# A change to a kernel

A Trainium2 kernel in raw Bass. Each change is traced through the code before it is run; then its result is given, and at the end why.

## The inputs

From the reference program:

~~~python
D_MODEL = 1024
BATCH = 1
SEQ = 512
DEPTH = 2
N_MIXERS = 3
BLOCK = 128
ROPE_THETA = 500000.0
ROPE_FRAC = 4
EPS = 1e-6
NEG_INF = -1e30
A_HEADS = 8
A_QK_DIM = 128
A_ROPE_DIM = A_QK_DIM // ROPE_FRAC
A_NOPE_DIM = A_QK_DIM - A_ROPE_DIM
A_V_DIM = 128
A_KV_RANK = 256
IDX_HEADS = 16
IDX_DIM = 64
TOPK_MAX = 256
B_HEADS = 16
B_KV_HEADS = 4
B_HEAD_DIM = 64
B_WINDOW = 128
C_HEADS = 8
C_HEAD_DIM = 128
C_BRANCHES = ((128, 1), (512, 4), (2048, 16))
MEM_LEN = 256
MEM_HEADS = 4
MEM_HEAD_DIM = 64
MEM_WIDTH = MEM_HEADS * MEM_HEAD_DIM
D_FF = 2816
CONV_WIDTH = 3
MIX_WIDTH = 1024
OUT_IN = MIX_WIDTH + MEM_WIDTH
A_SPLITS = (A_HEADS * A_QK_DIM, A_KV_RANK, A_ROPE_DIM, IDX_HEADS * IDX_DIM, IDX_DIM, IDX_HEADS, MEM_WIDTH)
B_SPLITS = (B_HEADS * B_HEAD_DIM, B_KV_HEADS * B_HEAD_DIM, B_KV_HEADS * B_HEAD_DIM, MEM_WIDTH)
C_SPLITS = (C_HEADS * C_HEAD_DIM, C_HEADS * C_HEAD_DIM, C_HEADS * C_HEAD_DIM, MEM_WIDTH)
N_A = len(range(0, DEPTH, N_MIXERS))
EXPAND = 2
def setup_inputs(seed=0):
    out = dict(first_inputs(seed))
    for name, value in second_inputs(seed + 1).items():
        if name != "x":
            out[name + "_2"] = value
    return out
def setup_inputs(seed=0):
    import zlib
    import numpy as np
    out = dict(_drawn_inputs(seed))
    spreads = {}
    factors = {'g_mem': 8.0,
     'a_kv_norm': 6.797,
     'b_sinks': 5.94,
     'f_conv_b': 2.875,
     'a_norm_2': 5.295,
     'kv_norm_2': 64.0,
     'cmp_pos_k_2': 58.858,
     'cmp_pos_v_2': 30.176,
     'b_norm_2': 64.0,
     'final_norm_2': 29.799,
     'g_ffn': 3.87}
    for name, (base, spread) in spreads.items():
        noise = np.random.default_rng([zlib.crc32(name.encode()), seed]).standard_normal(out[name].shape)
        drawn = base * np.exp(spread * noise) if base else spread * noise
        out[name] = __import__('jax').numpy.asarray(drawn.astype(out[name].dtype))
    for name, factor in factors.items():
        out[name] = (out[name] * factor).astype(out[name].dtype)
    return out
~~~

## The kernel

This version passes the check below. Parts that the changes do not touch are left out, as marked.

~~~python
import concourse.bass as bass
from concourse import mybir
from contextlib import ExitStack
P = 128
S = 512
D = 1024
DT = D // P
NB = S // P
CB = 8
CW = CB * P
MEM = 256
FT = 2816 // P
CT = 2048 // P
DOWN_CHUNKS = -(-FT // CB)
OT = 10
OUT_CHUNKS = DT * OT // CB
EPS = 1e-6
NEG = -1e30
TAKEN = -3e38
TOPK = 128
NCMP = 32
FPAD = 544
TWO_PI = 6.283185307179586
PI_HI = 6.28125
PI_LO = TWO_PI - PI_HI
# ... lines 26 to 45 stand in the diff
for _name, _count in ROPES:
    RP[_name] = _t
    _t += _count
# ... lines 49 to 53 left out
BEHIND = {"affn": "aout", "bmix": "down0", "bffn": "bout", "final1": "down1", "kv2": "cout",
# ... lines 55 to 59 left out
USED = {name: sum(dict(NORMS)[n] for n in QUEUE[:k]) for k, name in enumerate(QUEUE)}
SBASE = [sum(k for n, k in NORMS[:q] if n not in PLAIN) for q in range(len(NORMS) + 1)]
HFBASE = {"ckv": 0}
# ... lines 63 to 69 stand in the diff
    _t += _count
POOL_CHUNKS = {"mem": (CH["mem"], CH["aq"] + 2), "aq": (CH["aq"] + 2, CH["aout"] + 2), "bq": (CH["bq"] + 2, CH["bout"] + 2)}
# ... lines 72 to 74 left out
        self.name, self.tiles, self.chunks, self.dv, self.scale = name, tiles, chunks, dv, scale
# ... lines 76 to 87 left out
        hh, b, _ = self.units[u]
        return b * (P // self.dv) + hh
    def keys(self, j):
        _, b, branch = self.units[j]
# ... lines 92 to 98 left out
        self.name, self.tiles, self.dv, self.scale, self.m, self.out0 = name, tiles, 64, 64.0 ** -0.5, 8, 0
# ... lines 100 to 105 left out
        branch, b = self.steps[k]
# ... lines 107 to 112 left out
        here = {bank for bank, _ in self.turned_columns(s)}
# ... lines 114 to 118 left out
    pair = [(hh, b) for hh in range(2) for b in range(NB)]
# ... lines 120 to 127 left out
    made["nq"] = Sweep("nq", 8, tile, done)
# ... lines 129 to 134 left out
VC, NVEC = {}, 0
for _name, _count in VECS:
# ... lines 137 to 140 left out
for _name, _count in CONSTS:
# ... lines 142 to 144 left out
SHUF64 = [(i + 8) % 16 if i < 16 else i for i in range(32)]
class At:
    def __init__(self, base, i=0, per=0):
        assert per % 2 == 0
        self.v = base + i * per if per else base
        self.par = base % 2
        self.half = base // 2 + i * (per // 2) if per else base // 2
        self.args = (base, i, per)
    def __add__(self, k):
        return At(self.args[0] + k, *self.args[1:])
class Links:
    def __init__(self, eng, sem):
        self.eng, self.sem, self.n, self.shift = eng, sem, 0, 0
# ... lines 158 to 166 left out
        self.shift, self.at = i * per, self.n
# ... lines 168 to 170 left out
def build(nc, wstream, xin, memin, posin, vecin, cstin, tab2in, out):
    f32, f32r, i32 = mybir.dt.float32, mybir.dt.float32r, mybir.dt.int32
    ALU, ACT = mybir.AluOpType, mybir.ActivationFunctionType
    ds = bass.ds
    place = [-(-nc.sbuf_base // 32) * 32]
    def put(name, cols, dt=f32, at=None):
        if at is None:
            at, place[0] = place[0], place[0] + -(-4 * cols // 32) * 32
            assert place[0] <= nc.sbuf_top, (name, place[0] - nc.sbuf_top)
        return nc.alloc_sbuf_tensor_at(name, [P, cols], dt, offset=at)
# ... lines 181 to 191 stand in the diff
    s_sb, p_sb, pT = put("s_sb", 2 * S, at=sc0), put("p_sb", 2 * S, at=sc0 + 4 * KB), put("pT", 2 * S, at=sc0 + 8 * KB)
    o_sb, qraw, rtmp = put("o_sb", S, at=sc0 + 12 * KB), put("qraw", S, at=sc0 + 14 * KB), put("rtmp", S, at=sc0 + 16 * KB)
    qs, qn = put("qs", 2 * S, at=sc0 + 18 * KB), put("qn", 2 * S, at=sc0 + 22 * KB)
    vraw, ysb = put("vraw", S, at=sc0 + 26 * KB), put("ysb", S, at=sc0 + 28 * KB)
    om = put("om", S, at=sc0 + 26 * KB)
    ktmp = put("ktmp", 2 * S, at=sc0 + 4 * KB)
# ... lines 198 to 203 left out
    kvf = put("kvf", 2 * S, at=sc0 + 24 * KB)
    g0 = place[0]
    half = FT * S * 4
    place[0] += 2 * half
    g1 = g0 + half
    tab64, fac_mem = put("tab64", 2 * S), put("fac_mem", MEM)
# ... lines 210 to 217 left out
    widx = put("widx", NB * 16)
# ... lines 219 to 232 left out
    b_k, b_v = put("b_k", 8 * S, at=g0 + 20 * KB), put("b_v", NB * 256, at=g0 + 36 * KB)
    fold = [put("fold_k", 4 * FPAD, at=g0), put("fold_v", 4 * FPAD, at=g0 + 16 * FPAD)]
    win = put("win", 2 * CW, at=sc0 + 16 * KB)
# ... lines 236 to 241 stand in the diff
    gate = put("gate", NB * 48, at=g1 + 34 * KB)
    hidx, hidt = put("hidx", 2 * P, at=g1 + 36 * KB), put("hidt", 2 * P, at=g1 + 37 * KB)
    hidf = [put("hidf_k", 2 * P, at=g1 + 38 * KB), put("hidf_v", 2 * P, at=g1 + 43 * KB)]
    hid_hi, hid_lo = put("hid_hi", 4 * P, f32r, at=g1 + 39 * KB), put("hid_lo", 4 * P, f32r, at=g1 + 41 * KB)
    zsil = put("zsil", 8 * S, at=g1)
# ... lines 247 to 252 left out
    def V(name, k=0):
        return vec[:, VC[name] + k:VC[name] + k + 1]
# ... lines 255 to 263 left out
    MX, NEGM = range(2)
    def of_pass(tile, g, r, n=1):
        return tile[:, (g % 2) * 8 + r:(g % 2) * 8 + r + n]
    with ExitStack() as ctx:
        def sem(name):
            return ctx.enter_context(nc.semaphore(name))
        def bank(name):
            return ctx.enter_context(nc.psum_tensor(name, [P, 512], f32))
        pj = [bank("pj0"), bank("pj1")]
        ps = [bank("ps0"), bank("ps1")]
        pt = [bank("pt0"), bank("pt1")]
        po = [bank("po0"), bank("po1")]
# ... lines 276 to 281 left out
        chunk_used = sem("chunk_used")
        pj_free = [sem("pj_free0"), sem("pj_free1")]
# ... lines 284 to 290 left out
        kv_scaled, silu_ready, rck_ready, folded = (
            sem("kv_scaled"), sem("silu_ready"), sem("rck_ready"), sem("folded"))
# ... lines 293 to 303 left out
        step_copied, step_valued = sem("step_copied"), sem("step_valued")
        om_ready = sem("om_ready")
# ... lines 306 to 312 stand in the diff
        hid_x, hid_th, hid_f, hid_turned, hid_hi_ready, hid_ready = (
            sem(n) for n in ("hid_x", "hid_th", "hid_f", "hid_turned", "hid_hi_ready", "hid_ready"))
        gate_done = sem("gate_done")
# ... lines 316 to 323 left out
        def all_normed(eng, name):
            for m in (-2, -1):
                eng.wait_ge(*normed(name, dict(NORMS)[name] + m))
        @block.sync
        def _(sp):
# ... lines 329 to 339 left out
            with sp.Fori(1, NCHUNKS // 2) as i:
                for par in range(2):
                    c = At(par, i, 2)
                    sp.wait_ge(lo_ready, c.v + 1)
                    sp.dma_start(raw[:, par * CW:(par + 1) * CW],
                                 wstream[ds(c.v, 1), :, :].rearrange("a p c -> p (a c)")).then_inc(chunk_loaded[par], 16)
# ... lines 346 to 350 left out
        NORM = {
            "mem": (memT, MEM, "g_mem", 0, memn_hi, memn_lo), "amix": (xT, S, "g_mix", 0, h_hi, h_lo),
            "ckv": (ckv, S, "a_kv_norm", 0, c_hi, c_lo), "affn": (xT, S, "g_ffn", 0, h_hi, h_lo),
            "bmix": (xT, S, "g_mix", DT, h_hi, h_lo), "bffn": (xT, S, "g_ffn", DT, h_hi, h_lo),
# ... lines 355 to 361 stand in the diff
            eng.sem_inc(settled, 1)
        def chunks_of(j):
            def last(m):
# ... lines 365 to 400 left out
        NSA = ATT["nq"]
# ... lines 402 to 448 left out
            def split_lo(c):
                pool.wait_ge(hi_ready, c.v + 1)
                pool.wait_ge(lo_ready, c.v + 2)
                here = slice(c.par * CW, (c.par + 1) * CW)
                nc.gpsimd.tensor_tensor(w_lo[:, here], raw[:, here], w_hi[:, here].bitcast(f32),
                                        ALU.subtract).then_inc(lo_ready, 1)
# ... lines 455 to 489 left out
        def _(act):
            act.sem_inc(sq_used, 2)
            def split_hi(c):
                if isinstance(c.v, int) and c.v >= NCHUNKS:
                    return
                act.wait_ge(chunk_loaded[c.par], c.half * 16 + 16)
                act.wait_ge(chunk_used, c.v + 1)
                nc.scalar.activation(w_hi[:, c.par * CW:(c.par + 1) * CW], raw[:, c.par * CW:(c.par + 1) * CW],
                                     ACT.Copy).then_inc(hi_ready, 1)
# ... lines 499 to 509 left out
            def gained(name, i, j):
                src, n, gain, first, hi, _ = NORM[name]
                m = i * 2 + j
                scale = gg[:, sl(m, 1)] if name == "conv" else vec[:, sl(m + VC[gain] + first, 1)]
                settle(act)
                nc.scalar.activation(hi[:, sl(m * n, n)], src[:, sl(m * n, n)], ACT.Copy,
                                     scale=scale).then_inc(hhi_ready, 1)
# ... lines 517 to 528 left out
            def turn(t, c, number, dst, src, n=S, func=ACT.Copy, scale=1.0, taken=False):
                if not taken:
                    take(vraw[:, 0:n], t, c, n)
                act.wait_ge(v_turned, number + 1)
                return nc.scalar.activation(dst, src, func, scale=scale)
            def bank3(number, lo, n):
                return pt[number % 2][:, :].rearrange("p (b c) -> p b c", b=NB)[:, :, lo:lo + n]
# ... lines 536 to 811 left out
            with act.Fori(0, CT) as i:
# ... lines 813 to 817 left out
                act.wait_ge(pj_free[t.par], (t + 2).half + 2)
                nc.scalar.activation(fd[:, :], zr[:, :], ACT.Silu).then_inc(silu_ready, 1)
                split_hi(c + 5)
                act.wait_ge(pj_free[(t + 3).par], (t + 3).half + 2)
                settle(act)
                nc.scalar.activation(G_hi[:, ds(i * S, S)], fg[:, :], ACT.Copy).then_inc(g_hi_ready, 1)
# ... lines 824 to 827 left out
            def window_hi(k):
                which, part = pieces[k]
# ... lines 830 to 835 stand in the diff
                split_hi(c + 2)
                act.wait_ge(kv_scaled, k + 1)
                here = slice(t.par * S, t.par * S + S)
                for g in range(2):
                    at, rows = (2 * pair + g) * FPAD, slice(g * 64, g * 64 + 64)
# ... lines 841 to 866 stand in the diff
                        rows = slice(b * NCMP, (b + 1) * NCMP)
# ... lines 868 to 900 stand in the diff
        def _(dve):
            link = Links(dve, dve_step)
            for b in range(2):
                dve.sem_inc(pj_free[b], 1)
# ... lines 905 to 907 left out
            dve.sem_inc(roped, 1)
# ... lines 909 to 911 left out
            def split_lo(c):
                if isinstance(c.v, int) and c.v >= NCHUNKS:
                    return
                dve.wait_ge(hi_ready, c.v + 1)
                here = slice(c.par * CW, (c.par + 1) * CW)
                nc.vector.tensor_tensor(w_lo[:, here], raw[:, here], w_hi[:, here].bitcast(f32),
                                        ALU.subtract).then_inc(lo_ready, 1)
            def complete(c):
                dve.wait_ge(chunk_used, c.v + 3)
            def means(name):
                k = dict(NORMS)[name]
                blocks = NORM[name][1] // P
                if name in BEHIND:
                    dve.wait_ge(rest_used, list(BEHIND).index(name) + 1)
# ... lines 926 to 944 left out
            def lowest(name, m, j):
                src, n, gain, first, hi, lo = NORM[name]
                s = SBASE[NQ[name]] + m
                dve.wait_ge(hhi_ready, s + 1)
                scale = gg[:, sl(m, 1)] if name == "conv" else vec[:, sl(m + VC[gain] + first, 1)]
                here = sl(m * n, n)
                settle(dve)
                nc.vector.scalar_tensor_tensor(out=lo[:, here], in0=src[:, here], scalar=scale,
                                               in1=hi[:, here].bitcast(f32), op0=ALU.mult,
                                               op1=ALU.subtract).then_inc(h_ready[j], 1)
            def have_factor(name):
                dve.wait_ge(fac_ready, SPREADS.index(name) + 1)
            def scaled(name, dst, t, n=S):
                nc.vector.tensor_tensor(dst, pj[t.par][:, 0:n], fac[name][:, 0:n], ALU.mult).then_inc(pj_free[t.par], 1)
# ... lines 959 to 975 left out
            def apply(name):
# ... lines 977 to 982 left out
                dve.wait_ge(factor_ready, STATS.index(name) + 1)
# ... lines 984 to 1003 left out
                    if m:
                        low(m - 1)
# ... lines 1006 to 1025 stand in the diff
                if ph.name in ("amem", "bmem"):
                    return
                t = query_at(ph, i, j)[1]
                par = j % 2
                dst, src = qs[:, par * S:(par + 1) * S], qn[:, par * S:(par + 1) * S]
                tab, mask = {"aq": (tab128, SHUF128), "bq": (tab_b, SHUF64), "nq": (tab64, SHUF64)}[ph.name]
                if half == 0:
                    rope_start(dst, src, tab, mask, t)
                else:
                    rope_end(dst, tab).then_inc(roped, 1)
            def take_query(ph, i, j):
                c, t = query_at(ph, i, j)
                dve.wait_ge(chunk_used, c.v + 3)
# ... lines 1039 to 1158 left out
            def sweep_pass(t, p):
# ... lines 1160 to 1163 left out
                dst = om if p else o_sb
                part = nc.vector.tensor_tensor(dst[:, :].rearrange("p (r c) -> p r c", r=8),
                                               po[(t * 3 + p) % 2][:, :].rearrange("p (r c) -> p r c", r=8),
                                               c.unsqueeze(2).broadcast_to([P, 8, 64]), ALU.mult)
                if p:
                    part.then_inc(om_ready, 1)
                    dve.wait_ge(om_ready, t * 2 + p)
                    part = nc.vector.tensor_tensor(o_sb[:, :], o_sb[:, :], om[:, :], ALU.add)
                part.then_inc(o_scaled, 1)
# ... lines 1173 to 1177 left out
            def gated_lo(t):
                here = slice(t * S, (t + 1) * S)
                dve.wait_ge(out_hi, NSA.first_tile + t + 1)
# ... lines 1181 to 1187 stand in the diff
                take_query(NSA, 0, 1)
                split_lo(At(CH["nq"] + 2))
# ... lines 1190 to 1328 left out
                last = nc.vector.tensor_scalar(kidx[:, hh * S:(hh + 1) * S], ktmp[:, S:2 * S], V("half", hh), None,
                                               ALU.mult)
# ... lines 1331 to 1394 left out
            dve.wait_ge(rs_ready, STATS.index("ckv") + 1)
# ... lines 1396 to 1411 left out
            dve.wait_ge(rs_ready, STATS.index("bmix") + 1)
# ... lines 1413 to 1416 left out
            for k in range(4):
                c, t = At(CH["bfront"] + k), At(TL["bfront"] + k)
# ... lines 1419 to 1425 stand in the diff
                        dve.wait_ge(v_turned, TN["bv"] + 1)
                    scaled("bmix", vraw[:, :], t)
# ... lines 1428 to 1432 left out
            def convolved(i, o, first=False):
                for e in range(2):
# ... lines 1435 to 1439 left out
                    dve.wait_ge(pj_free[t.par], t.half + 2)
                    complete(c + 1)
                    nc.vector.tensor_tensor(fb[:, :], fa[:, :], pj[(t + 1).par][:, :],
                                            ALU.mult).then_inc(pj_free[(t + 1).par], 1)
                    if first and e == 0:
                        two_factors()
                    dve.wait_ge(pj_free[(t + 1).par], (t + 1).half + 2)
# ... lines 1447 to 1480 left out
            def take_kv(k):
                c, t = At(CH["cmp_kv"] + k), At(TL["cmp_kv"] + k)
                complete(c)
                if k >= 2:
                    dve.wait_ge(folded, k - 1)
                here = slice(t.par * S, t.par * S + S)
                nc.vector.tensor_tensor(kvf[:, here], pj[t.par][:, :], fac["kv2"][:, :], ALU.mult).then_inc(kv_scaled, 1)
                dve.wait_ge(kv_scaled, k + 1)
                dve.sem_inc(pj_free[t.par], 1)
            def window(n):
                which, part = n // 2, n % 2
# ... lines 1492 to 1496 left out
                if which:
                    dve.wait_ge(win_ready, n - 1)
                nc.vector.tensor_tensor(win[:, here].rearrange("p (l g n) -> p l g n", l=CB, g=4), tokens, positions,
                                        ALU.add).then_inc(win_summed, 1)
            def window_lo(n):
                which, part = n // 2, n % 2
                here = slice(part * CW, (part + 1) * CW)
# ... lines 1504 to 1534 stand in the diff
                dve.wait_ge(hid_f, which + 1)
            def hidden_lo(which):
                here = slice(2 * which * P, 2 * (which + 1) * P)
# ... lines 1538 to 1581 stand in the diff
        @block.tensor
        def _(pe):
            pe.sem_inc(chunk_used, 2)
# ... lines 1585 to 1589 left out
            def product(acc, w0, cpar, x, first, last):
                col = cpar * CW + w0 * P
                passes = ((w_hi, 0), (w_hi, 1), (w_lo, 0))
                for k, (w, part) in enumerate(passes):
                    mm = nc.tensor.matmul(acc, w[:, col:col + P], x[part], start=first and k == 0, stop=last and k == 2)
                return mm
            def arrived(c):
                pe.wait_ge(lo_ready, c.v + 3)
            def free(t):
                pe.wait_ge(pj_free[t.par], t.half + 1)
            def project(c, t, hi, lo, n=S, norm=None, some=range(CB)):
# ... lines 1601 to 1603 left out
                for k in some:
                    if norm:
                        pe.wait_ge(*normed(norm, k))
# ... lines 1607 to 1655 left out
            def turn(t, number, src=None, width=P, blocks=NB):
                pe.wait_ge(pj_free[t.par], t.half + 2)
                src = vraw[:, :] if src is None else src
                for b in range(blocks):
                    mm = nc.tensor.transpose(pt[number % 2][0:width, b * P:(b + 1) * P], src[:, b * width:(b + 1) * width],
                                             ident)
                mm.then_inc(v_turned, 1)
# ... lines 1663 to 1973 left out
            with pe.Fori(1, CT) as i:
                for k in range(4):
                    project(At(CH["conv"] + k, i, 4), At(TL["conv"] + k, i, 4), h_hi, h_lo)
            down("cout", 2, CT, g_ready, 2 * FT + CT + 1)
# ... lines 1978 to 2030 stand in the diff
def kernel(**inputs):
    import numpy as np
# ... lines 2033 to 2036 left out
    def cols(w, k, c0, n=P):
        b = np.zeros((P, P), f)
        b[:, 0:n] = w[k * P:(k + 1) * P, c0:c0 + n]
        return b
    def picked(w, k, index):
        return w[k * P:(k + 1) * P][:, index]
    zero = np.zeros((P, P), f)
    chunks = []
    def chunk(blocks):
        chunks.append(np.stack(list(blocks) + [zero] * (CB - len(blocks)), axis=1))
    def plain(w, c0, count, kt=CB):
        for m in range(count):
            blocks = [cols(w, k, c0 + m * P) for k in range(kt)]
            for n in range(0, kt, CB):
                chunk(blocks[n:n + CB])
    def packed(w):
        blocks = [cols(w, k, m * P) for m in range(DT) for k in range(OT)]
        for n in range(0, DT * OT, CB):
            chunk(blocks[n:n + CB])
    wa, wb, wn, wkv = a["a_w_in"][0], a["b_w_in"][0], a["b_w_in_2"][0], a["w_kv_2"]
# ... lines 2057 to 2070 left out
        chunk([picked(wa, k, order) for k in range(DT)])
    def head_keys_values(h):
        blocks = []
# ... lines 2074 to 2097 left out
    for m in range(CT):
        for part in (1, 2, 3, 0):
# ... lines 2100 to 2116 stand in the diff
    stream = np.stack(chunks).reshape(NCHUNKS, P, CW)
    def tiles(v):
# ... lines 2119 to 2125 left out
    cmp = [np.where((n < NCMP - 1) & (16 * n + 31 <= b * P + q), 0.0, NEG) for b in range(NB)]
# ... lines 2127 to 2161 left out
~~~

## The check

Each version is built for the chip and then run in the instruction-level simulator with its race detector on. The run must end, and the outputs must be finite and agree with the reference within bounds. A version can fail by a data race, a semaphore race, a deadlock, NaN or inf, wrong values, a read of memory that it has not written, or a refusal by the build. The simulator fills memory that was never written with NaN and refuses most reads of bytes that still belong to an earlier tile.

## Change 1, to the kernel above

~~~diff
--- before.py
+++ after.py
@@ -26,20 +26,26 @@
 ROUNDER = 12582912.0
 STAGES = [("afront", 2), ("idx", 8), ("ckv", 2), ("mem", 8), ("aq", 18), ("aout", OUT_CHUNKS), ("up0", 2 * FT),
           ("down0", DT * DOWN_CHUNKS), ("bfront", 4), ("bq", 8), ("bmem", 2), ("bout", OUT_CHUNKS), ("up1", 2 * FT),
-          ("down1", DT * DOWN_CHUNKS), ("conv", 4 * CT), ("cout", 2 * DT), ("cmp_kv", 4), ("cmp", 8), ("nkv_s", 4), ("cmp2", 1),
-          ("nkv_w", 4), ("gates", 1), ("nz", 8), ("nq", 8), ("nout", DT)]
+          ("down1", DT * DOWN_CHUNKS), ("conv", 4 * CT), ("cout", 2 * DT), ("cmp_kv", 4), ("shared", 26), ("nq", 8), ("nout", DT)]
 CH, NCHUNKS = {}, 0
 for _name, _count in STAGES:
     CH[_name] = NCHUNKS
     NCHUNKS += _count
 TILES = [("afront", 2), ("idx", 8), ("ckv", 2), ("mem", 8), ("aq", 26), ("aout", 8), ("up0", 2 * FT), ("down0", 8),
          ("bfront", 4), ("bq", 8), ("bmem", 2), ("bout", 8), ("up1", 2 * FT), ("down1", 8), ("conv", 4 * CT),
-         ("cout", 8), ("cmp_kv", 4), ("cmp", 2), ("nkv_s", 4), ("cmp2", 2),
-         ("nkv_w", 4), ("gates", 1), ("nz", 8), ("nq", 8), ("nout", 8)]
+         ("cout", 8), ("cmp_kv", 4), ("shared", 19), ("nq", 8), ("nout", 8)]
 TL, _t = {}, 0
 for _name, _count in TILES:
     TL[_name] = _t
     _t += _count
+SHARED = ["ks0", "vs0", "ks1", "c0", "vs1", "c1", "kw0", "c2", "vw0", "c3", "kw1", "c4", "vw1", "c5", "c6", "c7", "gates",
+          "nz0", "nz1", "cmp2", "nz2", "nz3", "nz4", "nz5", "nz6", "nz7"]
+TAKES = {"c": 0, "cmp": 2}
+SHARED_TILE, _t = {}, 0
+for _name in SHARED:
+    SHARED_TILE[_name] = TL["shared"] + _t
+    _t += TAKES.get(_name[:-1], 1)
+assert _t == dict(TILES)["shared"] and len(SHARED) == dict(STAGES)["shared"]
 ROPES = [("kidx", 1), ("idx", 8), ("aq", 8), ("bk", 2), ("bq", 8), ("nk_s", 2), ("nk_w", 2),
          ("nq", 8)]
 RP, _t = {}, 0
@@ -63,7 +69,7 @@
 SPREADS = ("amix", "mem", "affn", "bmix", "bffn", "kv2")
 RESIDUALS = {name: DT * k for k, name in enumerate(("aout", "down0", "bout", "down1", "cout", "nout"))}
 NBASE = [sum(k for n, k in NORMS[:q] if n != "final1") for q in range(len(NORMS) + 1)]
-TURNS = [("widx", 1), ("memv", 4), ("bv", 2), ("nv_s", 2), ("cmpv", 1), ("nv_w", 2), ("gates", 1)]
+TURNS = [("widx", 1), ("memv", 4), ("bv", 2), ("nv_s", 2), ("nv_w", 2), ("gates", 1), ("cmpv", 1)]
 TN, _t = {}, 0
 for _name, _count in TURNS:
     TN[_name] = _t
@@ -181,11 +187,14 @@
     xT = put("xT", DT * S)
     h_hi, h_lo = put("h_hi", DT * S, f32r), put("h_lo", DT * S, f32r)
     raw = put("raw", 2 * CW)
+    w0 = place[0]
     w_hi, w_lo = put("w_hi", 2 * CW, f32r), put("w_lo", 2 * CW, f32r)
+    w_both = put("w_both", 4 * CW, f32r, at=w0)
     KB = 1024
     mem1 = place[0]
     place[0] += 6 * KB
     mem_k1, mem_v1 = put("mem_k1", 4 * MEM, at=mem1), put("mem_v1", 2 * MEM, at=mem1 + 4 * KB)
+    k_in, k_rot, k_tmp = put("k_in", S, at=mem1), put("k_rot", S, at=mem1 + 2 * KB), put("k_tmp", S, at=mem1 + 4 * KB)
     s_third, pc = put("s_third", 2 * S, at=mem1), put("pc", 2 * P, at=mem1 + 4 * KB)
     sc0 = place[0]
     place[0] += 30 * KB
@@ -236,6 +245,7 @@
     win_hi = [put("win_k_hi", 2 * CW, f32r, at=g1), put("win_v_hi", 2 * CW, f32r, at=sc0)]
     win_lo = [put("win_k_lo", 2 * CW, f32r, at=g1 + 8 * KB), put("win_v_lo", 2 * CW, f32r, at=sc0 + 8 * KB)]
     n_k = {"slc": put("n_ks", 4 * S, at=g0 + 18 * KB), "win": put("n_kw", 4 * S, at=g1 + 18 * KB)}
+    v_in = put("v_in", S, at=g0 + 26 * KB)
     turned, slots = [pT, put("pT1", 2 * S, at=g0 + 28 * KB)], [s_sb, p_sb, s_third]
     n_v = {"slc": put("n_vs", NB * 256, at=g0 + 34 * KB), "win": put("n_vw", NB * 256, at=g0 + 38 * KB)}
     cmp_k, cmp_v = put("cmp_k", 4 * NCMP, at=g0 + 42 * KB), put("cmp_v", 4 * NB * 64, at=g1 + 26 * KB)
@@ -306,7 +316,7 @@
         o_scaled, o_turned = sem("o_scaled"), sem("o_turned")
         out_hi, out_ready = sem("out_hi"), sem("out_ready")
         y_ready = sem("y_ready")
-        roped = sem("roped")
+        roped, k_roped = sem("roped"), sem("k_roped")
         v_turned = sem("v_turned")
         act_ready, g_hi_ready, g_ready = sem("act_ready"), sem("g_hi_ready"), sem("g_ready")
         win_summed, win_hi_ready, win_ready = sem("win_summed"), sem("win_hi_ready"), sem("win_ready")
@@ -355,7 +365,9 @@
             "final1": (xT, S, "g_final", 0, None, None), "conv": (xT, S, "a_norm", 0, h_hi, h_lo),
             "kv2": (xT, S, "kv_norm", 0, h_hi, h_lo), "q2": (xT, S, "b_norm", 0, h_hi, h_lo),
             "final2": (xT, S, "final_norm", 0, None, None)}
-        HIDDEN = [po[0], ps[0]]
+        HIDDEN, COMPRESSED = [po[0], ps[0]], [ps[1], po[1]]
+        def shared_at(name):
+            return At(CH["shared"] + SHARED.index(name)), At(SHARED_TILE[name])
         def sum_banks(name):
             return {"ckv": (*ps, *po), "mem": (pt[1], po[0])}.get(name, (*ps, *pt))
         def settle(eng):
@@ -830,6 +842,31 @@
                 act.wait_ge(win_summed, k + 1)
                 nc.scalar.activation(win_hi[which][:, part * CW:(part + 1) * CW], win[:, part * CW:(part + 1) * CW],
                                      ACT.Copy).then_inc(win_hi_ready, 1)
+            def hidden_hi(which):
+                act.wait_ge(hid_turned, which + 1)
+                nc.scalar.activation(hid_hi[:, 2 * which * P:2 * (which + 1) * P], HIDDEN[which][:, 0:2 * P],
+                                     ACT.Copy).then_inc(hid_hi_ready, 1)
+            def hidden_tanh(which):
+                act.wait_ge(hid_x, which + 1)
+                nc.scalar.activation(hidt[:, :], hidt[:, :], ACT.Tanh, scale=0.7978845608028654).then_inc(hid_th, 1)
+            def spread_keys(branch, pair):
+                act.wait_ge(k_roped, (2 if branch == "win" else 0) + pair + 1)
+                for g in range(2):
+                    for hh in range(2):
+                        col = (2 * pair + g) * S
+                        last = nc.scalar.activation(n_k[branch][hh * 64:hh * 64 + 64, col:col + S],
+                                                    k_tmp[g * 64:g * 64 + 64, :], ACT.Copy)
+                last.then_inc(roped, 1)
+            def turned_values(branch, k):
+                number = TN["nv_s" if branch == "slc" else "nv_w"] + k
+                act.wait_ge(v_turned, number + 1)
+                nc.scalar.activation(n_v[branch][:, :].rearrange("p (b c) -> p b c", b=NB)[:, :, k * P:(k + 1) * P],
+                                     bank3(number, 0, P), ACT.Copy)
+            def silu_of(n):
+                t = shared_at(f"nz{n}")[1]
+                act.wait_ge(pj_free[t.par], t.half + 2)
+                nc.scalar.activation(zsil[:, n * S:(n + 1) * S], kvf[:, t.par * S:(t.par + 1) * S],
+                                     ACT.Silu).then_inc(silu_ready, 1)
             for k in range(4):
                 c, t = At(CH["cmp_kv"] + k), At(TL["cmp_kv"] + k)
                 which, pair = k // 2, k % 2
@@ -841,26 +878,55 @@
                     nc.scalar.activation(fold[which][0:64, at:at + S], kvf[rows, here], ACT.Copy)
                     last = nc.scalar.activation(fold[which][64:P, at:at + S - 1], kvf[rows, t.par * S + 1:t.par * S + S], ACT.Copy)
                 last.then_inc(folded, 1)
-                if k:
-                    window_hi(k - 1)
-            window_hi(3)
-            for which in range(2):
-                for n in range(4):
-                    split_hi(At(CH["cmp"] + 4 * which + n + 2))
-                act.wait_ge(hid_x, which + 1)
-                nc.scalar.activation(hidt[:, :], hidt[:, :], ACT.Tanh, scale=0.7978845608028654).then_inc(hid_th, 1)
-            def hidden_hi(which):
-                act.wait_ge(hid_turned, which + 1)
-                nc.scalar.activation(hid_hi[:, 2 * which * P:2 * (which + 1) * P], HIDDEN[which][:, 0:2 * P],
-                                     ACT.Copy).then_inc(hid_hi_ready, 1)
-            for s, (kn, vn, branch) in enumerate((("nk_s", "nv_s", "slc"), ("nk_w", "nv_w", "win"))):
-                if s:
-                    c, t = At(CH["cmp2"]), At(TL["cmp2"] + 1)
-                    split_hi(c + 2)
+                if k == 3:
+                    window_hi(0)
+            for name in SHARED:
+                c, t = shared_at(name)
+                split_hi(c + 2)
+                if name == "ks0":
+                    window_hi(1)
+                if name == "vs0":
+                    spread_keys("slc", 0)
+                if name == "ks1":
+                    window_hi(2)
+                if name == "c0":
+                    window_hi(3)
+                    turned_values("slc", 0)
+                if name == "vs1":
+                    spread_keys("slc", 1)
+                if name == "c2":
+                    turned_values("slc", 1)
+                if name == "vw0":
+                    spread_keys("win", 0)
+                if name == "kw1":
+                    hidden_tanh(0)
+                if name == "c4":
+                    turned_values("win", 0)
+                if name == "vw1":
+                    spread_keys("win", 1)
+                if name == "c5":
+                    hidden_hi(0)
+                if name == "c6":
+                    act.wait_ge(chunk_used, shared_at("vw1")[0].v + 3)
+                    for m in range(DT):
+                        gained("q2", m // 2, m % 2)
+                if name == "gates":
+                    turned_values("win", 1)
+                    hidden_tanh(1)
+                if name == "nz1":
+                    act.wait_ge(v_turned, TN["gates"] + 1)
+                    nc.scalar.activation(gate[:, :].rearrange("p (b c) -> p b c", b=NB), bank3(TN["gates"], 0, 48),
+                                         ACT.Sigmoid).then_inc(gate_done, 1)
+                    hidden_hi(1)
+                    silu_of(0)
+                    silu_of(1)
+                if name == "cmp2":
+                    t = t + 1
                     act.wait_ge(chunk_used, c.v + 3)
                     again = pj[t.par][:, 0:P].rearrange("p (g n) -> p g n", g=4).unsqueeze(2).broadcast_to([P, 4, NB, NCMP])
-                    nc.scalar.activation(vraw[:, :].rearrange("p (g b n) -> p g b n", g=4, b=NB), again,
+                    nc.scalar.activation(v_in[:, :].rearrange("p (g b n) -> p g b n", g=4, b=NB), again,
                                          ACT.Copy).then_inc(pj_free[t.par], 1)
+                if name == "nz3":
                     act.wait_ge(v_turned, TN["cmpv"] + 1)
                     act.wait_ge(zeroed, 3)
                     for b in range(NB):
@@ -868,33 +934,8 @@
                         here = cmp_v[rows, :].rearrange("p (g c) -> p g c", g=4)[:, :, b * 64:(b + 1) * 64]
                         nc.scalar.activation(here, pt[TN["cmpv"] % 2][rows, :].rearrange("p (g c) -> p g c", g=4)[:, :, 0:64],
                                              ACT.Copy)
-                stage = ("nkv_s", "nkv_w")[s]
-                for k in range(2):
-                    c, t = At(CH[stage] + k), At(TL[stage] + k)
-                    split_hi(c + 2)
-                    if s == 0:
-                        hidden_hi(k)
-                for k in range(2):
-                    c, t = At(CH[stage] + 2 + k), At(TL[stage] + 2 + k)
-                    split_hi(c + 2)
-                    turn(t, c, TN[vn] + k,
-                         n_v[branch][:, :].rearrange("p (b c) -> p b c", b=NB)[:, :, k * P:(k + 1) * P],
-                         bank3(TN[vn] + k, 0, P), taken=True)
-            act.wait_ge(chunk_used, CH["nkv_w"] + 3 + 3)
-            for m in range(DT):
-                gained("q2", m // 2, m % 2)
-            c, t = At(CH["gates"]), At(TL["gates"])
-            split_hi(c + 2)
-            turn(t, c, TN["gates"], gate[:, :].rearrange("p (b c) -> p b c", b=NB), bank3(TN["gates"], 0, 48),
-                 func=ACT.Sigmoid, taken=True).then_inc(gate_done, 1)
-            with act.Fori(0, 4) as i:
-                for k in range(2):
-                    c, t = At(CH["nz"] + k, i, 2), At(TL["nz"] + k, i, 2)
-                    split_hi(c + 2)
-                    act.wait_ge(pj_free[t.par], t.half + 2)
-                    settle(act)
-                    nc.scalar.activation(zsil[:, ds((i * 2 + k) * S, S)], kvf[:, t.par * S:(t.par + 1) * S],
-                                         ACT.Silu).then_inc(silu_ready, 1)
+                if name[0:2] == "nz" and int(name[2]) > 1:
+                    silu_of(int(name[2]))
             sweep()
             residual("final2", 1)
         @block.vector
@@ -1006,20 +1047,20 @@
                 if hi is not None:
                     low(k - 1)
                 all_normed(dve, name)
-            def rope(dst, src, tab, mask, t):
-                rope_start(dst, src, tab, mask, t)
-                return rope_end(dst, tab)
-            def rope_start(dst, src, tab, mask, t):
+            def rope(dst, src, tab, mask, t, other=rtmp):
+                rope_start(dst, src, tab, mask, t, other)
+                return rope_end(dst, tab, other)
+            def rope_start(dst, src, tab, mask, t, other=rtmp):
                 dve.wait_ge(pj_free[t.par], t.half + 2)
                 nc.vector.tensor_tensor(dst, src, tab[:, 0:S], ALU.mult)
-                link(nc.vector.stream_shuffle(rtmp[:, :], src, mask))
-            def rope_end(dst, tab):
-                link(nc.vector.tensor_tensor(rtmp[:, :], rtmp[:, :], tab[:, S:2 * S], ALU.mult))
-                return nc.vector.tensor_tensor(dst, dst, rtmp[:, :], ALU.add)
-            def spread_keys(dst, pair, apart=1):
+                link(nc.vector.stream_shuffle(other[:, :], src, mask))
+            def rope_end(dst, tab, other=rtmp):
+                link(nc.vector.tensor_tensor(other[:, :], other[:, :], tab[:, S:2 * S], ALU.mult))
+                return nc.vector.tensor_tensor(dst, dst, other[:, :], ALU.add)
+            def spread_keys(dst, pair):
                 for g in range(2):
                     for hh in range(2):
-                        col = ((2 * pair + g) * apart + hh * (apart - 1)) * S
+                        col = ((2 * pair + g) * 2 + hh) * S
                         last = nc.vector.tensor_copy(dst[hh * 64:hh * 64 + 64, col:col + S], ktmp[g * 64:g * 64 + 64, 0:S])
                 return last
             def query(ph, i, j, half):
@@ -1181,7 +1222,7 @@
                 nc.vector.tensor_tensor(G_lo[:, here], ysb[:, :], G_hi[:, here].bitcast(f32),
                                         ALU.subtract).then_inc(out_ready, 1)
             def sweep():
-                dve.wait_ge(silu_ready, CT + dict(STAGES)["nz"])
+                dve.wait_ge(silu_ready, CT + 8)
                 take_query(NSA, 0, 0)
                 for part in range(2):
                     query(NSA, 0, 0, part)
@@ -1419,7 +1460,7 @@
                 split_lo(c + 2)
                 if k < 2:
                     link(rope(ktmp[:, 0:S], qraw[:, :], tab_b, SHUF64, t))
-                    spread_keys(b_k, k, 2).then_inc(roped, 1)
+                    spread_keys(b_k, k).then_inc(roped, 1)
                 else:
                     complete(c)
                     if k == 3:
@@ -1504,31 +1545,16 @@
                 dve.wait_ge(win_hi_ready, n + 1)
                 nc.vector.tensor_tensor(win_lo[which][:, here], win[:, here], win_hi[which][:, here].bitcast(f32),
                                         ALU.subtract).then_inc(win_ready, 1)
-            for k in range(2):
-                split_lo(At(CH["cmp_kv"] + k + 2))
-                take_kv(k)
-            dve.wait_ge(folded, 2)
-            window(0)
-            window(1)
-            for k in range(2):
-                split_lo(At(CH["cmp_kv"] + k + 4))
-                take_kv(k + 2)
-                window_lo(k)
-            dve.wait_ge(folded, 4)
-            window(2)
-            window(3)
-            window_lo(2)
-            window_lo(3)
-            for which in range(2):
-                for n in range(4):
-                    split_lo(At(CH["cmp"] + 4 * which + n + 2))
-                c, t = At(CH["cmp"] + 4 * which + 3), At(TL["cmp"] + which)
+            def hidden_in(which):
+                c = shared_at(("c3", "c7")[which])[0]
+                bank_ = COMPRESSED[which]
                 complete(c)
-                nc.vector.tensor_copy(hidx[:, :], pj[t.par][:, 0:2 * P]).then_inc(pj_free[t.par], 1)
-                dve.wait_ge(pj_free[t.par], t.half + 2)
+                link(nc.vector.tensor_copy(hidx[:, :], bank_[:, 0:2 * P]))
+                link(nc.vector.tensor_tensor(hidx[:, :], hidx[:, :], bank_[:, 2 * P:4 * P], ALU.add))
                 link(nc.vector.tensor_tensor(hidt[:, :], hidx[:, :], hidx[:, :], ALU.mult))
                 link(nc.vector.tensor_scalar(hidt[:, :], hidt[:, :], 0.044715, 1.0, ALU.mult, ALU.add))
                 nc.vector.tensor_tensor(hidt[:, :], hidt[:, :], hidx[:, :], ALU.mult).then_inc(hid_x, 1)
+            def hidden_out(which):
                 dve.wait_ge(hid_th, which + 1)
                 link(nc.vector.tensor_scalar(hidt[:, :], hidt[:, :], 0.5, 0.5, ALU.mult, ALU.add))
                 nc.vector.tensor_tensor(hidf[which][:, :], hidt[:, :], hidx[:, :], ALU.mult).then_inc(hid_f, 1)
@@ -1538,44 +1564,66 @@
                 dve.wait_ge(hid_hi_ready, which + 1)
                 nc.vector.tensor_tensor(hid_lo[:, here], HIDDEN[which][:, 0:2 * P], hid_hi[:, here].bitcast(f32),
                                         ALU.subtract).then_inc(hid_ready, 1)
+            def key_tile(c, t, number):
+                complete(c)
+                scaled("kv2", k_in[:, :], t)
+                dve.wait_ge(roped, RP["nk_s"] + 1 + number)
+                rope(k_tmp[:, :], k_in[:, :], tab64, SHUF64, t, k_rot).then_inc(k_roped, 1)
+                dve.wait_ge(k_roped, number + 1)
+            def value_tile(c, t, number):
+                complete(c)
+                dve.wait_ge(v_turned, number)
+                scaled("kv2", v_in[:, :], t)
+            for k in range(4):
+                split_lo(At(CH["cmp_kv"] + k + 2))
+                take_kv(k)
+                if k >= 2:
+                    dve.wait_ge(folded, 2)
+                    window(k - 2)
             dve.wait_ge(ld["tab2"], 16)
-            for s, (kn, branch) in enumerate((("nk_s", "slc"), ("nk_w", "win"))):
-                if s:
-                    c, t = At(CH["cmp2"]), At(TL["cmp2"])
-                    split_lo(c + 2)
+            for name in SHARED:
+                c, t = shared_at(name)
+                split_lo(c + 2)
+                if name in ("ks0", "ks1", "kw0", "kw1"):
+                    key_tile(c, t, ("ks0", "ks1", "kw0", "kw1").index(name))
+                if name in ("vs0", "vs1", "vw0", "vw1", "gates"):
+                    value_tile(c, t, TN["nv_s"] + ("vs0", "vs1", "vw0", "vw1", "gates").index(name))
+                if name == "ks0":
+                    window_lo(0)
+                if name == "vs0":
+                    window_lo(1)
+                    dve.wait_ge(folded, 4)
+                    window(2)
+                if name == "ks1":
+                    window(3)
+                if name == "vs1":
+                    window_lo(2)
+                if name == "c1":
+                    window_lo(3)
+                if name in ("c3", "c7"):
+                    hidden_in(("c3", "c7").index(name))
+                if name in ("c4", "gates"):
+                    hidden_out(("c4", "gates").index(name))
+                if name == "c6":
+                    hidden_lo(0)
+                    for m in range(DT):
+                        lowest("q2", m, m % 2)
+                if name == "nz1":
+                    hidden_lo(1)
+                if name == "cmp2":
                     complete(c)
                     nc.vector.tensor_copy(cmp_k[:, :], pj[t.par][:, 0:P]).then_inc(pj_free[t.par], 1)
-                stage = ("nkv_s", "nkv_w")[s]
-                for k in range(4):
-                    c, t = At(CH[stage] + k), At(TL[stage] + k)
-                    split_lo(c + 2)
+                if name[0:2] == "nz":
+                    n = int(name[2])
                     complete(c)
-                    if k < 2:
-                        scaled("kv2", qraw[:, :], t)
-                        link(rope(ktmp[:, 0:S], qraw[:, :], tab64, SHUF64, t))
-                        spread_keys(n_k[branch], k).then_inc(roped, 1)
-                        if s == 0:
-                            hidden_lo(k)
-                    else:
-                        dve.wait_ge(v_turned, TN["nv_w" if s else "nv_s"] + k - 2)
-                        scaled("kv2", vraw[:, :], t)
-            for m in range(DT):
-                lowest("q2", m, m % 2)
-            split_lo(At(CH["gates"] + 2))
-            c, t = At(CH["gates"]), At(TL["gates"])
-            complete(c)
-            dve.wait_ge(v_turned, TN["gates"])
-            scaled("kv2", vraw[:, :], t)
-            dve.wait_ge(gate_done, 1)
-            early = gate[:, 0:16]
-            link(nc.vector.tensor_scalar(early, early, V("rowvalid"), None, ALU.mult))
-            with dve.Fori(0, 4) as i:
-                for k in range(2):
-                    c, t = At(CH["nz"] + k, i, 2), At(TL["nz"] + k, i, 2)
-                    split_lo(c + 2)
-                    complete(c)
-                    dve.wait_ge(silu_ready, i * 2 + (k + CT - 1))
+                    if n >= 2:
+                        dve.wait_ge(silu_ready, CT + n - 1)
                     scaled("kv2", kvf[:, t.par * S:(t.par + 1) * S], t)
+                if name == "nz3":
+                    dve.wait_ge(gate_done, 1)
+                    early = gate[:, 0:16]
+                    link(nc.vector.tensor_scalar(early, early, V("rowvalid"), None, ALU.mult))
+            dve.wait_ge(roped, RP["nk_s"] + 1 + 4)
             sweep()
             residual("nout", 1)
             norm("final2")
@@ -1978,53 +2026,55 @@
             first_two("cmp_kv", "kv2")
             for k in range(2, 4):
                 project(At(CH["cmp_kv"] + k), At(TL["cmp_kv"] + k), h_hi, h_lo)
-            for which in range(2):
-                t = At(TL["cmp"] + which)
-                free(t)
-                for n in range(4):
-                    c = At(CH["cmp"] + 4 * which + n)
-                    arrived(c)
-                    pe.wait_ge(win_ready, 2 * which + n // 2 + 1)
-                    for step in range(4):
-                        l = 4 * n + step
-                        here = slice(l * P, (l + 1) * P)
-                        cols = slice(c.par * CW + 2 * step * P, c.par * CW + 2 * (step + 1) * P)
-                        for k, (x, w) in enumerate(((win_hi, w_hi), (win_hi, w_lo), (win_lo, w_hi))):
-                            mm = nc.tensor.matmul(pj[t.par][:, 0:2 * P], x[which][:, here], w[:, cols],
-                                                  start=l == 0 and k == 0, stop=l == 15 and k == 2)
-                    mm.then_inc(chunk_used, 1)
+            def compressed(name):
+                c, (which, n) = shared_at(name)[0], divmod(int(name[1]), 4)
+                bank_ = COMPRESSED[which]
+                arrived(c)
+                pe.wait_ge(win_ready, 2 * which + n // 2 + 1)
+                for step in range(4):
+                    l = 4 * n + step
+                    here = slice(l * P, (l + 1) * P)
+                    at = c.par * CW + 2 * step * P
+                    both = w_both[:, :].rearrange("p (a c) -> p a c", a=2)[:, :, at:at + 2 * P]
+                    nc.tensor.matmul(bank_[:, :].rearrange("p (a c) -> p a c", a=2), win_hi[which][:, here], both,
+                                     start=l == 0, stop=l == 15)
+                    mm = nc.tensor.matmul(bank_[:, 0:2 * P], win_lo[which][:, here], w_hi[:, at:at + 2 * P],
+                                          start=False, stop=l == 15)
+                mm.then_inc(chunk_used, 1)
             def turn_hidden(which):
                 pe.wait_ge(hid_f, which + 1)
                 for m in range(2):
                     mm = nc.tensor.transpose(HIDDEN[which][:, m * P:(m + 1) * P], hidf[which][:, m * P:(m + 1) * P], ident)
                 mm.then_inc(hid_turned, 1)
-            def kv_tiles(stage, vn):
-                for k in range(4):
-                    c, t = At(CH[stage] + k), At(TL[stage] + k)
-                    project(c, t, h_hi, h_lo)
-                    if stage == "nkv_s" and k < 2:
-                        turn_hidden(k)
-                    if k == 3:
-                        turn(At(TL[stage] + 2), TN[vn])
-                turn(At(TL[stage] + 3), TN[vn] + 1)
-            kv_tiles("nkv_s", "nv_s")
-            c = At(CH["cmp2"])
-            arrived(c)
-            for which in range(2):
-                t = At(TL["cmp2"] + which)
-                free(t)
-                pe.wait_ge(hid_ready, which + 1)
-                for m in range(2):
-                    here = slice((2 * which + m) * P, (2 * which + m + 1) * P)
-                    mm = product(pj[t.par][:, 0:P], 2 * which + m, c.par, (hid_hi[:, here], hid_lo[:, here]), m == 0, m == 1)
-            mm.then_inc(chunk_used, 1)
-            turn(At(TL["cmp2"] + 1), TN["cmpv"])
-            kv_tiles("nkv_w", "nv_w")
-            project(At(CH["gates"]), At(TL["gates"]), h_hi, h_lo, norm="q2")
-            turn(At(TL["gates"]), TN["gates"])
-            with pe.Fori(0, 4) as i:
-                for k in range(2):
-                    project(At(CH["nz"] + k, i, 2), At(TL["nz"] + k, i, 2), h_hi, h_lo)
+            def compressed_out(c):
+                arrived(c)
+                for which in range(2):
+                    t = At(SHARED_TILE["cmp2"] + which)
+                    free(t)
+                    pe.wait_ge(hid_ready, which + 1)
+                    for m in range(2):
+                        here = slice((2 * which + m) * P, (2 * which + m + 1) * P)
+                        mm = product(pj[t.par][:, 0:P], 2 * which + m, c.par, (hid_hi[:, here], hid_lo[:, here]), m == 0, m == 1)
+                mm.then_inc(chunk_used, 1)
+            turned_behind = {"ks1": ("vs0", TN["nv_s"]), "kw0": ("vs1", TN["nv_s"] + 1), "kw1": ("vw0", TN["nv_w"]),
+                             "c6": ("vw1", TN["nv_w"] + 1), "nz0": ("gates", TN["gates"])}
+            for name in SHARED:
+                c, t = shared_at(name)
+                if name[:-1] == "c":
+                    compressed(name)
+                elif name == "cmp2":
+                    compressed_out(c)
+                else:
+                    project(c, t, h_hi, h_lo, norm="q2" if name == "gates" else None)
+                if name in turned_behind:
+                    of, number = turned_behind[name]
+                    turn(shared_at(of)[1], number, src=v_in[:, :])
+                if name == "c4":
+                    turn_hidden(0)
+                if name == "nz0":
+                    turn_hidden(1)
+                if name == "nz2":
+                    turn(At(SHARED_TILE["cmp2"] + 1), TN["cmpv"], src=v_in[:, :])
             sweep()
             down("nout", 1, DT, out_ready, ATT["nq"].first_tile + 8 + 1)
             norm("final2")
@@ -2100,17 +2150,22 @@
             plain(a["a_w_in_2"][0], part * CT * P + m * P, 1)
     plain(a["a_w_out_2"][0], 0, DT, CT)
     plain(wkv, 0, 4)
-    for which in ("k", "v"):
-        blocks = [cols(a[f"cmp_w1_{which}_2"], k, m * P) for k in range(16) for m in range(2)]
-        for n in range(0, 32, CB):
-            chunk(blocks[n:n + CB])
-    plain(wkv, 2 * 256, 4)
     w2k, w2v = a["cmp_w2_k_2"], a["cmp_w2_v_2"]
-    chunk([np.concatenate([w2k[k * P:(k + 1) * P]] * 2, 1) for k in range(2)] + [cols(w2v, k, 0, 64) for k in range(2)])
-    plain(wkv, 4 * 256, 4)
     branchwise = 1024 + np.arange(48).reshape(16, 3).T.reshape(-1)
-    chunk([np.concatenate([picked(wn, k, branchwise), np.zeros((P, P - 48), f)], 1) for k in range(DT)])
-    plain(wn, 1072, 8)
+    for name in SHARED:
+        kind, n = name[:-1], name[-1]
+        if kind in ("ks", "vs", "kw", "vw"):
+            plain(wkv, ("ks", "vs", "kw", "vw").index(kind) * 256 + 512 + int(n) * P, 1)
+        elif kind == "c":
+            which, part = divmod(int(n), 4)
+            w1 = a[f"cmp_w1_{'kv'[which]}_2"]
+            chunk([cols(w1, 4 * part + k, m * P) for k in range(4) for m in range(2)])
+        elif kind == "nz":
+            plain(wn, 1072 + int(n) * P, 1)
+        elif name == "cmp2":
+            chunk([np.concatenate([w2k[k * P:(k + 1) * P]] * 2, 1) for k in range(2)] + [cols(w2v, k, 0, 64) for k in range(2)])
+        else:
+            chunk([np.concatenate([picked(wn, k, branchwise), np.zeros((P, P - 48), f)], 1) for k in range(DT)])
     plain(wn, 0, 8)
     plain(a["b_w_out_2"][0], 0, DT)
     assert len(chunks) == NCHUNKS, (len(chunks), NCHUNKS)
~~~

### Trace

1. Hunks in order.
- STAGES/TILES: cmp..nz merge into "shared", 26 chunks, 19 tiles; `SHARED`, `SHARED_TILE`.
- TURNS: cmpv moves last.
- New `w_both` over w_hi/w_lo; `k_in`, `k_rot`, `k_tmp` at mem1; `v_in` at g0+26 KB; semaphore `k_roped`.
- `COMPRESSED = [ps[1], po[1]]`, `shared_at`.
- ACT: key spreading moves here; turned values, silu and tanh unrolled over SHARED.
- DVE: rope takes `other`; `key_tile`, `value_tile`, `hidden_in`, `hidden_out`; windows reordered.
- PE: `compressed` with two matmuls per step, `turned_behind`.
- Host: chunks in SHARED order.

2. Counts. Chunks: 8+4+1+4+1+8 = 26. Old tiles were 21; the two cmp tiles go, leaving 19. `TAKES.get(_name[:-1], 1)` gives 0 for c0..c7 and 2 for "cmp2". Relative tiles: ks0 0, vs0 1, ks1 2, vs1 3, kw0 4, vw0 5, kw1 6, vw1 7, gates 8, nz0 9, nz1 10, cmp2 11 and 12, nz2 13, up to nz7 18. The total matches. Host column offsets: ks 512, vs 768, kw 1024, vw 1280, equal to the old 2*256 and 4*256 runs.

3. Space. k_in, k_rot, k_tmp fill the 6 KB of mem1. v_in spans g0+26..28 KB, between n_ks (18..26 KB) and pT1 (28 KB). fold ends at 2*16*544 = 17408 bytes, below 18 KB. `w_both` covers 16 KB, w_hi then w_lo, so a=0 is hi and a=1 is lo.

4. `compressed` accumulation. Could the second matmul overwrite? At l=0 the first matmul has start and writes all 512 columns, setting every bit; the second adds into columns 0:256. The Trainium skill, "PSUM — Partial Sum Buffer", states that the last flag changes nothing on trn2, so `stop` on both at l=15 leaves the sum intact. `hidden_in` copies 0:256, links, and adds 256:512 with a single PSUM input. The sum is hi·hi + lo·hi + hi·lo as before. The output is exactly one bank. Banks ps[1] and po[1] differ from HIDDEN po[0] and ps[0]. Their earlier users lie in lines left out.

5. Window chain. `window(2)` and `window(3)` wait `win_ready` n-1 = 1, 2, met by `window_lo(0)` at ks0 and `window_lo(1)` at vs0. win_hi[1] at sc0..8 KB and win_lo[1] at 8..16 KB no longer collide with the ropes, which use mem1. c0 needs win_ready 1, c2 needs 2, c4 needs 3 (vs1), c6 needs 4 (c1); each is issued on DVE earlier than the chunk it gates. ACT order is window_hi 0,1,2,3, matching `win_hi_ready` n+1. n_k["win"] at g1+18 KB stays clear of win_k at g1..16 KB.

6. zsil over win_k. zsil is g1..16 KB, read as win_hi[0]/win_lo[0] by c0..c3. `silu_of(0)` waits pj_free of nz0, which follows DVE `complete(nz0)`, so the c3 matmuls finished.

7. Keys. `key_tile` number n waits `roped` RP+1+n before writing k_tmp; with the initial `dve.sem_inc(roped, 1)` this is the spread of key n-1 on ACT. k_in rewrite follows `dve.wait_ge(k_roped, number + 1)`. rope_start waits pj_free t.half+2 for k_in. ACT spread waits k_roped 1,2,3,4 in order. The final wait RP+1+4 precedes the sweep, which reuses mem1. The chain closes.

8. v_in reuse on DVE. `value_tile` waits `v_turned >= number`, the previous transpose. With base N = TN["nv_s"]: vs0 N, vs1 N+1, vw0 N+2, vw1 N+3, gates N+4, cmpv N+5. PE turns occur at ks1, kw0, kw1, c6, nz0, nz2, in numeric order. Deadlock question: DVE vs1 needs the turn at ks1, vw0 the one at kw0, vw1 the one at kw1, gates the one at c6; each lies earlier on PE, and DVE has issued split_lo two ahead. ACT writes v_in at cmp2 after waiting `v_turned` TN["gates"]+1 at nz1, so the gates transpose is complete.

9. pt bank reuse. Turn k writes pt[k%2]; turn k+2 rewrites it; `turned_values` has no increment. Is the ACT read ordered before the rewrite?
- N read at ACT c0 (index 3), rewritten at PE kw1 (index 10). `arrived(kw1)` depends on split_hi(kw1), issued at ACT index 8, after the copy. The Trainium skill, "PSUM — Partial Sum Buffer", calls the ScalarE queue strict FIFO; several later ACT instructions with increments stand between.
- N+1 read at c2 (7), rewritten at c6 (14); split_hi(c6) is issued at index 12.
- N+2 read at c4 (11), rewritten at nz0 (17); split at index 15.
- N+3 read at gates (16), rewritten at nz2 (20); split_hi(nz2) is issued at index 18, after it.
The old `turn` relied on later increments too, with the same uninstrumented copy; here every rewrite hangs on a later ACT increment.

10. Hidden path. `hidden_in(0)` at c3, tanh at ACT kw1, `hidden_out(0)` at DVE c4, `turn_hidden(0)` at PE c4. DVE at c4 has split c6 already; ACT tanh at kw1 follows split_hi(vw1), which needs chunk_used of kw1−0+1, i.e. chunk c3 done (index 12−2 used needs value c+1 with initial 2, so index 10): kw1 project needs only earlier splits. No cycle. hidden_hi(0) at c5, hidden_lo(0) at c6 waits hid_hi_ready, so ACT and DVE never share po[0]. `hidden_in(1)` rewrites hidx and hidt after the wait on `hid_f`. hidden_hi(1) at ACT nz1 comes after split_hi(nz2), which needs cmp2−1... value 20+1 = 21 with initial 2 means 19 chunks done, indices 0..18; nz1 does not need hid_ready. Correcting the previous case likewise: split_hi(12) needs indices 0..10. Both hold. cmp2 waits hid_ready 2, given at DVE nz1.

11. q2 rescale. ACT `gained` overwrites h_hi after `chunk_used` vw1+3, the last kv2 reader. DVE `lowest` writes h_lo after hhi_ready, so transitively. PE gates waits `normed("q2")`. At ACT c6 split_hi(gates) precedes gained and needs indices 0..14; c6 needs win_ready 4 only. DVE c6 runs split_lo(gates), then lowest. Closed.

12. kvf and silu. nz parities: nz0 tile 9, nz1 10, nz2 13, nz3 14, alternating on. nz2 shares nz0's parity and waits silu CT+1, which is silu_of(0); nz3 waits CT+2; the pattern continues to nz7. nz0/nz1 overwrite kvf after `folded` 4. silu_of waits pj_free t.half+2 exactly. Can a later increment pass it? pj_free of nz0's parity next rises with tile 11 (DVE, cmp2); the wait remains satisfied only after nz0's own increment. Tile 12 is freed by ACT after chunk_used, when tile 10's increment has come through PE `free`. DVE reads one pj bank and ACT the other.

13. cmp_v copy at nz3 waits v_turned N+6; pt parity of cmpv differs from gates, read at nz1. The removed `settle(act)` served dynamic slices in a loop; the unrolled silu writes disjoint slices.

14. Weighing. No printed line gives a certain fault. The riskiest new access is the pt rewrite after the increment-free `turned_values`, closed by `arrived(c)` on a later split_hi; the f32r matmul on the aliased `w_both` follows `arrived(c)`, which covers both halves. The version should pass.

Verdict before the run: it passes the check (chance of passing: 66 in 100).

### Result

The version read memory that it had not written, or went out of bounds.

~~~text
RuntimeError: Attempt to read data for sbuf tensor w_both_55 (id: 12) accessed memory that's potentially conflicting with
  - w_hi_53 (line 186, 
~~~

## Trying a fix

The message, cut after `(line 186,`, says that a read through `w_both` met bytes that may belong to `w_hi`. The change places `w_both` at `w0`, over `w_hi` and `w_lo`. `split_hi` and `split_lo` write only through those two names, and nothing writes through `w_both`. `compressed` then reads `both` from it, so its first matmul, at c0, reads 8 KB of hi and 8 KB of lo owned by two other tensors. Semaphores cannot cure that: `arrived(c)` orders the data, not its ownership. The repair must give writers and readers one tensor while keeping the combined moving operand. Allocating only `w_both` and making the two names slices of it reaches every user at once. The new `k_in`, `k_rot`, `k_tmp` and `v_in` are written through their own names before being read.

~~~diff
--- before.py
+++ after.py
@@ -188,7 +188,6 @@
     h_hi, h_lo = put("h_hi", DT * S, f32r), put("h_lo", DT * S, f32r)
     raw = put("raw", 2 * CW)
-    w0 = place[0]
-    w_hi, w_lo = put("w_hi", 2 * CW, f32r), put("w_lo", 2 * CW, f32r)
-    w_both = put("w_both", 4 * CW, f32r, at=w0)
+    w_both = put("w_both", 4 * CW, f32r)
+    w_hi, w_lo = w_both[:, 0:2 * CW], w_both[:, 2 * CW:4 * CW]
     KB = 1024
     mem1 = place[0]
~~~

Every access to the split weights now names one tensor at the same addresses, so `both` reads bytes that `w_both` itself owns. The total stays 4 * CW columns, or 16 KB. Slicing a view again is already done after `rearrange` in `bank3`, and `bitcast` still acts on a slice. The risks are a left-out line that needs a tensor handle, and a later race or wrong value hidden because the run stopped early; the trace makes the latter moderate. Chance of passing: 81 in 100.

The patched version stopped with an error in the simulator.

~~~text
RuntimeError: I-11306: start=False matmul into ps1 outside an open accumulation group in that PSUM bank (none started, already stopped, or the data belongs to another group): missing start=True?
~~~

### A second try, on top of the first

The run shows that the first fault is gone: `compressed` now executes, and another fault that it hid shows. The message names a `start=False` matmul into `ps1`, which is `COMPRESSED[0]`, with no open group. At l == 0 the whole-bank matmul starts the group; l = 1 to 14 keep it open. At l == 15, in c3, that first matmul carries `stop=l == 15` and closes it, and the `win_lo` matmul then adds with `start=False`. Both stops are lines of the change; `po[1]` at c7 has the same slip. The repair must put the only stop on the last matmul. The pair is issued in reverse at l == 15, and the whole-bank matmul closes all 512.

~~~diff
--- before.py
+++ after.py
@@ -2036,8 +2036,8 @@
                     at = c.par * CW + 2 * step * P
                     both = w_both[:, :].rearrange("p (a c) -> p a c", a=2)[:, :, at:at + 2 * P]
-                    nc.tensor.matmul(bank_[:, :].rearrange("p (a c) -> p a c", a=2), win_hi[which][:, here], both,
-                                     start=l == 0, stop=l == 15)
-                    mm = nc.tensor.matmul(bank_[:, 0:2 * P], win_lo[which][:, here], w_hi[:, at:at + 2 * P],
-                                          start=False, stop=l == 15)
+                    pair = [(bank_[:, :].rearrange("p (a c) -> p a c", a=2), win_hi[which][:, here], both),
+                            (bank_[:, 0:2 * P], win_lo[which][:, here], w_hi[:, at:at + 2 * P])]
+                    for k, (acc, x, w) in enumerate(pair[::-1] if l == 15 else pair):
+                        mm = nc.tensor.matmul(acc, x, w, start=l == 0 and k == 0, stop=l == 15 and k == 1)
                 mm.then_inc(chunk_used, 1)
             def turn_hidden(which):
~~~

Each bank now has one start, the whole-bank matmul at l == 0, and one stop, the whole-bank matmul at l == 15, with 32 matmuls between and including them. `mm` is still the last issued, so `chunk_used` keeps its count, and the three products are the same sum. The remaining risks are a tracker that dislikes the half-bank add inside the group, and a later race or wrong value not yet reached. Chance of passing: 77 in 100.

The patched version passed the check.

The run confirms that both refusals are gone; the patched version was not run on a chip. The patch mainly quiets the check: addresses stay the same, and only the last pair of matmuls per bank changes places. It gives up nothing. "reads 8 KB of hi and 8 KB of lo" is false: `both` takes 1 KB of each per partition. The change adds the name `w_both`, so every line that uses it is printed, and none writes through it.

## Why change 1 failed

Two rules of the simulator decide the case. The first is ownership, given by the description of the check: most reads under one SBUF tensor of bytes written under another are refused. Before the change nothing printed read the split weights under a second name. Aliased space such as `s_sb` and `win_v_hi` at `sc0` passed because `window_hi` writes under the name that the matmul later reads.

The second rule comes from the second run: as its message puts it, a matmul with `start=False`, like these, needs a group that is open in its bank. The old loop ended its group with the last of its matmuls, `stop=l == 15 and k == 2`.

By the code only the checker objects to either fault. `arrived(c)` waits `lo_ready` c.v + 3, which follows `split_lo(c)` and, through `hi_ready`, `split_hi(c)`, so the addresses hold the right weights. The Trainium skill, "PSUM — Partial Sum Buffer", gives the flag `last_mm` no observable effect on trn2, so the sum would stand there too. Neither version was run on a chip.

The trace in hindsight. Step 3 saw the overlay, "`w_both` covers 16 KB, w_hi then w_lo, so a=0 is hi and a=1 is lo", and checked addresses only. Step 14 closed it with "the f32r matmul on the aliased `w_both` follows `arrived(c)`, which covers both halves". That wait settles order, not ownership. Listing the printed writers of `w_both` would have shown none.

Step 4 asked about the second fault and answered it for the chip: "`stop` on both at l=15 leaves the sum intact". It did not ask whether the simulator's account of groups lets a `start=False` matmul follow a stop. The patched version passed once the only stop stood on the last matmul.

Step 10 says that "DVE at c4 has split c6 already", which is false: c4 is index 11, and `split_lo(c + 2)` there splits index 13, which is c5. Its account of `split_hi` is muddled at first, but the corrected counts hold: `split_hi` of index 12 waits 13, chunks 0..10; index 20 waits 21, chunks 0..18. Step 14's "No printed line gives a certain fault" and "The version should pass" are false: under the rules of the simulator, the read through `w_both` and the matmul after the stop are both printed lines.

To carry over. When a change adds a tensor with `at=` over existing tensors, list the instructions that write under the new name before its first read; with none, this simulator refuses most such reads however well semaphores order them. A wide view is safe from this when the narrow names are slices of the one wide tensor. When a change splits an accumulation into matmuls of different widths, check also that no `start=False` matmul follows a stop in its bank before a new start, even where the chip ignores the flag.
